# A change to a kernel

A Trainium2 kernel in Tile. Each change is traced through the code before it is run; then its result is given, and at the end why.

## The inputs

From the reference program:

~~~python
D_MODEL = 1024
BATCH = 1
SEQ = 128
DEPTH = 2
DEC_BATCH = 1
DEC_SEQ = 1024
PAST_LEN = 128
GRID_W = 64
BRANCH_W = 512
N_BRANCH = 3
SSM_P = 16
SSM_G = BRANCH_W // SSM_P
SSM_N = 64
N_DIR = 2
FOURIER_GROUPS = 4
FOURIER_C = BRANCH_W // FOURIER_GROUPS
HEAD_DIM = 64
N_HEADS = BRANCH_W // HEAD_DIM
N_KV = 2
KV_GROUP = N_HEADS // N_KV
KV_W = N_KV * HEAD_DIM
Q_BLOCK = 128
ROPE_THETA = 10000.0
EPS = 1e-6
DT_MIN = 1e-3
DT_MAX = 1e-1
SPLITS = (BRANCH_W, 2 * BRANCH_W, 3 * BRANCH_W, 4 * BRANCH_W, 5 * BRANCH_W,
          5 * BRANCH_W + KV_W, 5 * BRANCH_W + 2 * KV_W)
IN_WIDTH = 6 * BRANCH_W + 2 * KV_W
kernel_name = 'hybrid_s5_fnet_gqa_diffusion_step'
~~~

The reference program's inputs, by name, type and shape:

~~~text
x_prompt: float32 [1, 128, 1024]
x_sample: float32 [1, 1024, 1024]
cache_k: float32 [1, 2, 128, 2, 64]
cache_v: float32 [1, 2, 128, 2, 64]
state_ssm: float32 [1, 2, 2, 32, 64, 2]
c: float32 [1, 1024]
c_ctx: float32 [1024]
norm_g: float32 [2, 1024]
ada_w: float32 [2, 1024, 3072]
ada_b: float32 [2, 3072]
w_in: float32 [2, 1024, 3328]
ssm_a_re: float32 [2, 2, 32, 64]
ssm_a_im: float32 [2, 2, 32, 64]
ssm_log_dt: float32 [2, 2, 32]
ssm_b_re: float32 [2, 2, 32, 64, 16]
ssm_b_im: float32 [2, 2, 32, 64, 16]
ssm_c_re: float32 [2, 2, 32, 16, 64]
ssm_c_im: float32 [2, 2, 32, 16, 64]
ssm_d: float32 [2, 512]
glu_w: float32 [2, 512, 1024]
fnet_w: float32 [2, 512, 512]
q_gain: float32 [2, 64]
k_gain: float32 [2, 64]
w_branch: float32 [2, 3, 512, 1024]
merge_w: float32 [2, 1024, 3072]
merge_b: float32 [2, 3072]
w_out: float32 [2, 1024, 1024]
final_g: float32 [1024]
~~~

## The kernel

This version passes the check below. Parts that the changes do not touch are left out, as marked.

~~~python
import math
from contextlib import ExitStack, contextmanager
import numpy as np
import concourse.bass as bass
import concourse.tile as tile
from concourse import mybir
F = mybir.dt.float32
R = mybir.dt.float32r
AF = mybir.ActivationFunctionType
OP = mybir.AluOpType
AX = mybir.AxisListType
PSUM = bass.MemoryType.PSUM
DRAM = bass.MemoryType.DRAM
D = 1024
DEPTH = 2
SP = 128
SL = 1024
NT = SP + SL
BW = 512
KD = D // 128
HD = 64
NH = 8
NG = 32
SP_P = 16
NSTATE = 64
EPS = 1e-6
TS = [(0, 384), (384, 384), (768, 384)]
C_AIN, C_AG, C_FIN, C_FG, C_Q, C_KV, C_CG = 0, 512, 1024, 1536, 2048, 2560, 2816
TWO_PI = 2.0 * math.pi
MAGIC = 12582912.0
def _split12(a):
    a = np.ascontiguousarray(a, np.float32)
    bits = a.view(np.uint32).astype(np.uint64)
    hi = (((bits + 0x7FF + ((bits >> 12) & 1)) >> 12) << 12).astype(np.uint32).view(np.float32)
    return hi, (a - hi).astype(np.float32)
def shape_constants():
# ... lines 37 to 54 left out
    col = np.tile(np.arange(64), SL // 64).astype(np.float32)
# ... lines 56 to 66 left out
    k["sel"] = np.tile(np.eye(2, dtype=np.float32), (2, 1))
    return k
def drive(*gens):
    live = [[0.0, g, float(t)] for g, t in gens]
    while live:
        e = min(live, key=lambda x: x[0])
        try:
            e[0] += (next(e[1]) or 1.0) / e[2]
        except StopIteration:
            live.remove(e)
class Program:
    def __init__(self, ctx, tc, I, O, dbg=None):
        self.ctx, self.tc, self.nc, self.I, self.O, self.dbg = ctx, tc, tc.nc, I, O, dbg or {}
        self.perm = ctx.enter_context(tc.tile_pool(name="perm", bufs=1))
        self.ps = ctx.enter_context(tc.tile_pool(name="ps", bufs=1, space=PSUM))
        self.dp = ctx.enter_context(tc.tile_pool(name="dr", bufs=1, space=DRAM))
        self.hh, self.hl = {}, {}
    def sb(self, tag, shape, dtype=F, bufs=1, pool=None):
        return (pool or self.perm).tile(shape, dtype, name=tag, tag=tag, bufs=bufs)
    def jo(self):
        return self.sb("jo", [128, 384], bufs=3)
    def jt(self, src):
        t = self.sb("jt", [128, 384], bufs=3)
        self.dma(t, src)
        return t
    def pst(self, tag, shape=(128, 512), dtype=F):
        return self.ps.tile(list(shape), dtype, name=tag, tag=tag, bufs={"pd": 2, "pt": 2, "pv": 1, "pa": 1}[tag])
    def dma(self, out, in_):
        if in_.dtype == R:
            out, in_ = out.bitcast(F), in_.bitcast(F)
        return self.nc.sync.dma_start(out, in_)
    def debug(self, name, ap, sl=None):
        if name in self.dbg:
            o = self.dbg[name]
            self.dma(o if sl is None else o[sl], ap)
    def act(self, out, in_, func=AF.Copy, bias=None, scale=None, accum=None):
        kw = {}
        if bias is not None:
            kw["bias"] = bias
        if scale is not None:
            kw["scale"] = scale
        if accum is not None:
            kw["accum_out"] = accum
        return self.nc.scalar.activation(out, in_, func, **kw)
    def tt(self, out, a, b, op, e=None):
        return (e or self.nc.vector).tensor_tensor(out=out, in0=a, in1=b, op=op)
    def stt(self, out, a, s, b, op0, op1, e=None, accum=None):
        kw = {} if accum is None else {"accum_out": accum}
        return (e or self.nc.vector).scalar_tensor_tensor(out, a, s, b, op0=op0, op1=op1, **kw)
    def sub_pool(self, out, a, hi):
        return self.tt(out, a, hi.bitcast(F), OP.subtract, e=self.nc.gpsimd)
    def split_sb(self, hi, lo, src):
        self.act(hi, src)
        self.sub_pool(lo, src, hi)
    def split_ps(self, hi, lo, src):
        self.act(hi, src)
        self.tt(lo, src, hi.bitcast(F), OP.subtract)
    def mm3(self, out, w, x, first, last):
        self.mm(out, w[0], x[0], first, False)
        self.mm(out, w[0], x[1], False, False)
        self.mm(out, w[1], x[0], False, last)
    def mm(self, out, w, x, first=True, last=True, **kw):
        return self.nc.tensor.matmul(out, w, x, start=first, stop=last, **kw)
    def tr(self, out, in_, ident=None):
        i = self.ident if ident is None else ident
        n = in_.shape[0]
        return self.nc.tensor.transpose(out, in_, i[:n, :n])
    def setup(self):
        nc, I = self.nc, self.I
# ... lines 136 to 139 left out
        self.ones = self.sb("ones", [128, 1])
# ... lines 141 to 156 left out
        ps = self.pst("pv")
# ... lines 158 to 177 left out
        self.xT_d = [self.dp.tile([D, NT], F, name=f"xTd{l}") for l in range(DEPTH)]
    def vec_cols(self, v):
        st = self.sb("fgst", [8, 128], pool=self.xp)
        self.dma(st, v.rearrange("(k p) -> k p", p=128))
        ps = self.pst("pv")
        self.tr(ps[:, :8], st)
        col = self.sb("fg", [128, 8], pool=self.xp)
        self.act(col, ps[:, :8])
        return col
    def wload(self, ap):
        nk = ap.shape[0] // 128
        st = self.sb("wst", [128, 4, 128], bufs=4)
        self.dma(st[:, :nk], ap.rearrange("(k p) n -> p k n", p=128))
        return st, nk
    def wsplit(self, st, nk):
        hi = self.sb("whi", [128, 4, 128], R, bufs=3)
        lo = self.sb("wlo", [128, 4, 128], R, bufs=3)
        self.act(hi[:, :nk], st[:, :nk])
        self.tt(lo[:, :nk], st[:, :nk], hi[:, :nk].bitcast(F), OP.subtract, e=self.nc.gpsimd)
        return hi, lo
    def dense_start(self):
        self.blocks, self.units, self.uload, self.usplit, self.upos = [], [], {}, {}, 0
        self.nl = self.nsplit = 0
    def dense_add(self, blocks):
        for b in blocks:
            b["u"] = []
            for ap in b["w"]:
                b["u"].append(len(self.units))
                self.units.append(ap)
            self.blocks.append(b)
    def dense_ahead(self, u, la=3, sa=1):
        while self.nl < min(len(self.units), u + la + 1):
            self.uload[self.nl] = self.wload(self.units[self.nl])
            self.nl += 1
        while self.nsplit < min(len(self.units), u + sa + 1):
            self.usplit[self.nsplit] = self.wsplit(*self.uload.pop(self.nsplit))
            self.nsplit += 1
    def dense(self, n):
        for _ in range(n):
            b = self.blocks.pop(0)
            u0 = b["u"][0]
            nk = b["nk"]
            if b.get("pre"):
                b["pre"]()
            js = b.get("js", (0, 1, 2))
            for j in js:
                w = TS[j][1]
                ps = self.pst("pd")
                for k in range(nk):
                    u = u0 + k // 4
                    if k % 4 == 0:
                        self.dense_ahead(u)
                    hi, lo = self.usplit[u]
                    self.mm3(ps[:, :w], (hi[:, k % 4], lo[:, k % 4]), b["rhs"](k, j), k == 0, k == nk - 1)
                    if k % 4 == 3 and k < nk - 1:
                        yield 4 * 3 * 163
                b["evac"](j, ps[:, :w])
                if j == js[-1]:
                    for u in b["u"]:
                        self.usplit.pop(u)
                yield 4 * 3 * 163
    def ada_gen(self, l, pool, parts, bufs=3, first=False):
        I = self.I
        if l not in self.mods:
            mod = self.sb(f"mod{l}", [128, 24, 2])
            A = self.sb(f"modA{l}", [128, 8, 2])
# ... lines 244 to 247 left out
        def load(i):
            o, k = units[i]
            st = self.sb("aw", [128, 2, 512], bufs=bufs, pool=pool)
            self.dma(st, I["ada_w"][l, 256 * k:256 * k + 256, 512 * o:512 * o + 512].rearrange("(a p) n -> p a n", p=128))
            ld[i] = st
        for i in range(bufs - 1):
            load(i)
        for i, (o, k) in enumerate(units):
            if i + bufs - 1 < len(units):
                load(i + bufs - 1)
            if k == 0:
                ps = self.ps.tile([128, 3, 512], F, name="pa", tag="pa", bufs=1)[:, 0]
# ... lines 260 to 285 left out
    def load_x(self):
        I = self.I
        self.xtok = []
        for j in range(3):
            xt = self.sb(f"hl{j}", [128, KD, 384]).rearrange("p k n -> p (k n)").rearrange("p (t d) -> p t d", t=3)
            for t in range(3 * j, 3 * j + 3):
                src = (I["x_prompt"][0] if t == 0 else I["x_sample"][0]).rearrange("(c s) d -> s c d", s=8)
                self.dma(xt[:, t % 3], src if t == 0 else src[t - 1])
                self.xtok.append(xt[:, t % 3])
    def x_gen(self, xT, ssq):
        scr = self.sb("hh2", [128, KD, 384]).rearrange("p k n -> p (k n)")
        for t in range(9):
# ... lines 298 to 311 left out
    def ssq_alloc(self):
        return [self.sb(f"ssq{j}", [128, 384], pool=self.np_) for j in range(3)]
    def ssq_add(self, acc, j, k, x):
        if k == 0:
            self.act(acc[j], x, AF.Square)
        else:
            sq = self.sb("sq", [128, 384], bufs=2, pool=self.np_)
            self.act(sq, x, AF.Square)
            self.tt(acc[j], acc[j], sq, OP.add)
    def rstd_cols(self, ssq, n):
        ms = self.sb("ms", [128, 9], bufs=2)
        self.nc.vector.tensor_scalar(ms[:, :n], ssq, 1.0 / D, EPS, op0=OP.mult, op1=OP.add)
        r = self.sb("rs", [128, 9], bufs=2)
        self.tt(r[:, :n], ms[:, :n], self.half9[:, :n], OP.pow, e=self.nc.gpsimd)
        return r
    def rstd_rows(self, r, bufs=2):
        pb = self.pst("pt")
        for i in range(3):
            self.tr(pb[:, 128 * i:128 * i + 128], r[:, i:i + 1].to_broadcast([128, 128]))
        rb = self.sb("rb", [128, 384], bufs=bufs, pool=self.np_)
        self.act(rb, pb[:, :384])
        return rb
    def rstd_of(self, acc, j):
        ps = self.pst("pv")
        for i in range(3):
            self.mm(ps[:, i:i + 1], acc[j][:, 128 * i:128 * i + 128], self.ones)
        return self.rstd_rows(self.rstd_cols(ps[:, :3], 3))
    def h_tiles(self, js=(0, 1, 2)):
        for j in js:
            self.hh[j] = self.sb(f"hh{j}", [128, KD, 384], R)
            self.hl[j] = self.sb(f"hl{j}", [128, KD, 384], R)
    def h_unit(self, l, j, k, src, tmp, act_mod, pool_lo):
        A, B = self.mods[l]["A"], self.mods[l]["B"]
        for (o, w, c) in (((0, 128, 0), (128, 256, 1)) if j == 0 else ((0, 384, 1),)):
            if act_mod:
                self.act(tmp[:, o:o + w], src[:, o:o + w], AF.Identity, scale=A[:, k, c:c + 1], bias=B[:, k, c:c + 1])
            else:
                self.nc.vector.tensor_scalar(tmp[:, o:o + w], src[:, o:o + w], A[:, k, c:c + 1], B[:, k, c:c + 1],
                                             op0=OP.mult, op1=OP.add)
        self.act(self.hh[j][:, k], tmp)
        self.tt(self.hl[j][:, k], tmp, self.hh[j][:, k].bitcast(F), OP.subtract, e=self.nc.gpsimd if pool_lo else None)
    def xr_tile(self):
        return self.sb("xr", [128, 384], bufs=3, pool=self.np_)
    def h_gen(self, l, xT, acc, js):
        for j in js:
            self.h_tiles((j,))
            rb = self.rstd_of(acc, j)
            for k in range(KD):
                xr = self.xr_tile()
                self.tt(xr, xT[:, k, 384 * j:384 * j + 384], rb, OP.mult)
                self.h_unit(l, j, k, xr, xr, k % 2 == 0, False)
                yield 500
    def rb_first_gen(self, xT, ssq):
        r = self.rstd_cols(ssq, 9)
        self.rb = [self.rstd_rows(r[:, 3 * j:3 * j + 3], 3) for j in range(3)]
        self.h_tiles()
        self.xr0 = self.sb("xr0", [128, KD, 384], pool=self.xp)
        for k in range(KD):
            self.tt(self.xr0[:, k], xT[:, k, 0:384], self.rb[0], OP.mult)
            yield 500
    def h_first_gen(self, xT, js, ks):
        for j in js:
            for k in ks:
                xr = self.xr_tile()
                src = self.xr0[:, k] if j == 0 else xr
                if j > 0:
                    self.tt(xr, xT[:, k, 384 * j:384 * j + 384], self.rb[j], OP.mult)
                self.h_unit(0, j, k, src, xr, k % 2 == 0, k % 4 == 3)
                yield 500
    def rhs_h(self, k, j):
        return self.hh[j][:, k], self.hl[j][:, k]
    def colblk(self, w, c0, b, nk=8):
        return [w[512 * u:512 * u + 512, c0 + 128 * b:c0 + 128 * b + 128] for u in range(nk // 4)]
    def dma_rows(self, d, b, j, t, store):
        r = slice(128 * b, 128 * b + 128)
        if not isinstance(d, tuple):
            parts = [(d[r, 384 * j:384 * j + 384], t)]
        elif j == 0:
            parts = [(d[0][r], t[:, 0:128]), (d[1][r, 0:256], t[:, 128:384])]
        else:
            parts = [(d[1][r, 384 * j - 128:384 * j + 256], t)]
        for m, v in parts:
            self.dma(*((m, v) if store else (v, m)))
    def store_blocks(self, w, c0, nb, dst, func, rhs=None, nk=8):
        out = []
        for b in range(nb):
            def evac(j, ps, b=b):
                o = self.jo()
                self.act(o, ps, func)
                self.dma_rows(dst, b, j, o, True)
            out.append(dict(w=self.colblk(w, c0, b, nk), nk=nk, rhs=rhs or self.rhs_h, evac=evac))
        return out
    def ssm_setup_gen(self, l):
        nc, I, P = self.nc, self.I, self.gp
        V = nc.vector
        S = {}
        def small(n, shape=(128, 32), tmp=True):
            return self.sb("sst_" + n if tmp else "ss_" + n, list(shape), pool=P if tmp else self.ep if n == "EB" else self.sp)
        lam = {}
# ... lines 411 to 431 left out
        th, mag, kk, sn, sh = small("th"), small("mag"), small("kk"), small("sn"), small("sh")
# ... lines 433 to 436 left out
        V.tensor_scalar(kk, kk, MAGIC, None, op0=OP.subtract)
# ... lines 438 to 445 left out
        self.act(sh, th, AF.Sin, scale=0.5)
# ... lines 447 to 459 left out
        def cmul(orr, oi, ar, ai, br, bi, n):
            self.tt(t1[:, :n], ar, br, OP.mult)
            self.tt(t2[:, :n], ai, bi, OP.mult)
            self.tt(orr, t1[:, :n], t2[:, :n], OP.subtract)
            self.tt(t1[:, :n], ar, bi, OP.mult)
            self.tt(t2[:, :n], ai, br, OP.mult)
            self.tt(oi, t1[:, :n], t2[:, :n], OP.add)
# ... lines 467 to 528 left out
    def u_load(self, a_d, o):
        U = self.sb("ssU", [128, 8, 145], bufs=2, pool=self.gp)
        self.nc.vector.memset(U[:, :, 16:17], 0.0)
        r = slice(128 * o, 128 * o + 128)
        self.dma(U[:, :, 0:16], a_d[0][r].rearrange("(g p) (s c) -> (p s) g c", p=16, s=8))
        self.dma(U[:, :, 17:145], a_d[1][r].rearrange("(g p) (s c) -> (p s) g c", p=16, s=8))
        return U
    def outer(self, a, b, c, d, g0, tag):
        e4 = lambda x: x[:, g0:g0 + 4][:, :, None, :].to_broadcast([128, 4, 16, 8])
        f4 = lambda x: x[:, g0:g0 + 4, :, None].to_broadcast([128, 4, 16, 8])
        x = self.sb("ss_o" + tag, [128, 4, 16, 8], bufs=1, pool=self.gp)
        y = self.sb("ss_o2", [128, 4, 16, 8], bufs=1, pool=self.gp)
        self.tt(x, e4(a), f4(b), OP.mult)
        self.tt(y, e4(c), f4(d), OP.mult, e=self.nc.gpsimd)
        return x, y
    def state_gen(self, l, a_d):
# ... lines 545 to 550 left out
        for i in range(8):
# ... lines 552 to 558 left out
            BA = self.sb("ss_BA", [128, 2, 4, 128], bufs=1, pool=self.gp)
# ... lines 560 to 565 left out
            U = Us[i // 2]
            for q in range(4):
                g = g0 + q
                ps = self.pst("pv") if q % 2 else self.ps.tile([128, 3, 512], F, name="pa", tag="pa", bufs=1)[:, 0]
# ... lines 570 to 578 left out
    def scan_gen(self, l):
        S, H = self.S, self.H
        for k in range(128):
            n = 2 if k < 16 else 1
            if n == 2:
                cur, nxt = H[:, :, :, k:k + 18:17], H[:, :, :, k + 1:k + 19:17]
                AR = S["AR"][:, :, :, None].to_broadcast([128, 2, 32, 2])
                AI = S["AI"][:, :, :, None].to_broadcast([128, 2, 32, 2])
            else:
                cur, nxt = H[:, :, :, k + 17:k + 18], H[:, :, :, k + 18:k + 19]
                AR, AI = S["AR"][:, :, :, None], S["AI"][:, :, :, None]
# ... lines 590 to 599 left out
    def finals(self, l):
        H = self.H
        fin = self.sb("ss_fin", [128, 2, 32], pool=self.gp)
        self.act(fin, H[:, :, :, 16])
        o = self.sb("qk_sq", [32, 2, 64, 2], pool=self.gp)
        for r in range(2):
            ps = self.pst("pv")
            self.tr(ps[:32, :128], fin[:, r])
            self.act(o[:, :, :, r], ps[:32, :128].rearrange("g (d n) -> g d n", d=2))
        self.dma(self.O[4][0, l].rearrange("d g n r -> g d n r"), o)
    def ssm_out_gen(self, l, a_d, y_d):
        nc, S, H = self.nc, self.S, self.H
        tp_d = self.dp.tile([8, 128, 8, 128], F, name=f"tpd{l}")
        Er, Ei = S["EC"][:, 0], S["EC"][:, 1]
        Cr, Cn = S["Cre"], S["Cim"]
        CK = self.sb("ss_CK", [128, 2, 4, 15, 16], pool=self.gp)
        nc.vector.memset(CK, 0.0)
        ca, tp = {}, {}
        U = {}
        def prep(i):
            g0 = 4 * i
            CA = self.sb("ss_CA", [128, 2, 4, 16, 8], bufs=2, pool=self.gp)
# ... lines 622 to 637 left out
            KV = self.sb("ss_KV", [128, 240], bufs=2, pool=self.gp)
# ... lines 639 to 644 left out
            T = self.sb("ss_TP", [128, 4, 16, 8], bufs=2, pool=self.gp)
# ... lines 646 to 651 left out
        for i in range(8):
# ... lines 653 to 658 left out
            if i % 2 == 0:
                Y = self.sb("ss_Y", [128, 8, 145], bufs=1, pool=self.gp)
            for q in range(4):
                g = g0 + q
                if q % 2 == 0:
                    pp = self.pst("pv") if q else self.ps.tile([128, 3, 512], F, name="pa", tag="pa", bufs=1)[:, 0]
# ... lines 665 to 679 left out
    def qkv_tables(self, l):
        nc, I, P = self.nc, self.I, self.gp
# ... lines 682 to 685 left out
        CG = self.sb("qk_CG", [128, 2, 8, 64], pool=P)
        SG = self.sb("qk_SG", [128, 2, 8, 64], pool=P)
# ... lines 688 to 696 left out
    def qkv_gen(self, l, qs_d, k_d, v_d, halves):
        nc, I, P = self.nc, self.I, self.gp
        w = I["w_in"][l]
        g, CG, SG = self.qkt
        for half in halves:
            c0 = C_Q + 384 * (1 - half)
            W = [[self.sb(f"qkW{u}{p}", [128, 4, 384], R, pool=P) for p in range(2)] for u in range(2)]
# ... lines 704 to 715 left out
            def post(t, ps):
                sq = self.sb("qk_j", [128, 64], bufs=1, pool=P)
                ss = self.sb("qk_ss", [128, 8], bufs=2, pool=P)
                for h in range(nh):
                    self.act(sq, ps[:, 64 * h:64 * h + 64], AF.Square, accum=ss[:, h:h + 1])
                nc.vector.tensor_scalar(ss[:, :nh], ss[:, :nh], 1.0 / HD, EPS, op0=OP.mult, op1=OP.add)
                rs = self.sb("qk_rs", [128, 8], bufs=2, pool=P)
                self.tt(rs[:, :nh], ss[:, :nh], self.half[:, :nh], OP.pow, e=nc.gpsimd)
                return rs
            def post2(t, ps, rs):
# ... lines 726 to 760 left out
                def tail():
                    pa = self.ps.tile([128, 3, 512], R, name="pa", tag="pa", bufs=1)
                    for f in fin:
                        f(pa[:, 2])
                    for h in range(0, nq, 4):
                        m = min(4, nq - h)
                        pT = pa[:, h // 4]
                        for i in range(m):
                            self.tr(pT[:, 128 * i:128 * i + 128], qt[:, h + i].rearrange("p a e -> p (a e)"), self.identr)
                        qo = self.sb("qk_qo", [128, 4, 128], R, bufs=2, pool=P)
                        self.act(qo[:, :m], pT[:, :128 * m].bitcast(F).rearrange("p (h n) -> p h n", n=128))
                        self.dma(qs_d[hq0 + h:hq0 + h + m, :, 128 * t:128 * t + 128].rearrange("h p n -> p h n"), qo[:, :m])
# ... lines 773 to 799 left out
        yield 400
    def v_split(self, vf, t, v_d):
        vv = self.sb("qk_vv", [128, 2, 2, 64], R, bufs=2, pool=self.gp)
        v3 = vf.rearrange("p (k e) -> p k e", e=64)
        self.act(vv[:, :, 0], v3)
        self.tt(vv[:, :, 1], v3, vv[:, :, 0].bitcast(F), OP.subtract)
        self.dma(v_d[:, :, t].rearrange("k p c -> p k c"), vv.rearrange("p k a e -> p k (a e)"))
    def k_split(self, k3, t, k_d):
        P = self.gp
        kk = self.sb("qk_kk", [128, 2, 2, 2, 64], R, bufs=2, pool=P)
        kb = k3[:, :, None, :].to_broadcast([128, 2, 2, 64])
        self.act(kk[:, 0], kb)
        self.tt(kk[:, 1], kb, kk[:, 0].bitcast(F), OP.subtract)
        def tail(pT):
            for a in range(2):
                for kv in range(2):
                    self.tr(pT[:, 128 * (2 * kv + a):128 * (2 * kv + a) + 128], kk[:, a, kv].rearrange("p u e -> p (u e)"), self.identr)
            ko = self.sb("qk_qo", [128, 4, 128], R, bufs=2, pool=P)
            self.act(ko, pT.bitcast(F).rearrange("p (h n) -> p h n", n=128))
            self.dma(k_d[:, :, :, 128 * t:128 * t + 128].rearrange("k a p n -> p (k a) n"), ko)
        return tail
    def fnet_tables(self):
        self.dftl = [self.sb(f"fn_t{i}", [128, 4, 512], R, pool=self.gp) for i in range(4)]
        for i in range(4):
            self.nc.gpsimd.dma_start(self.dftl[i], self.I["dft_l"][i])
        self.dftc = self.sb("dftc", [128, 256], pool=self.gp)
        self.dma(self.dftc, self.I["dft_c"])
        self.dftp = self.sb("dftp", [128, 256], pool=self.gp)
        self.dma(self.dftp, self.I["dft_p"])
        self.alt = self.sb("fn_alt", [128, 513], pool=self.gp)
        self.dma(self.alt, self.I["alt"].to_broadcast([128, 513]))
    def fnet_gen(self, l, f_d, zf):
        nc, P = self.nc, self.gp
        V = nc.vector
        for g in range(4):
            X = self.sb("fn_X", [128, NT], bufs=2, pool=P)
            self.dma(X, f_d[128 * g:128 * g + 128, :])
            EO = self.sb("fn_EO", [128, 1026], bufs=1, pool=P)
            E, O = EO[:, 0:514], EO[:, 514:1026]
# ... lines 839 to 848 left out
            AB = self.sb("fn_AB", [128, 2, 8, 128], R, bufs=1, pool=P)
# ... lines 850 to 864 left out
            pq = self.ps.tile([128, 3, 512], F, name="pa", tag="pa", bufs=1)
# ... lines 866 to 871 left out
            for a in range(2):
                self.mm(pq[:, 2, 0:128], ABp[:, 128 * a:128 * a + 128], self.dftp[:, 128 * a:128 * a + 128], a == 0, a == 1)
            Z = self.sb("fn_X", [128, NT], bufs=2, pool=P)
            Q = self.sb("fn_Q", [128, 512], bufs=1, pool=P)
            self.act(Q, pq[:, 1])
            Pp = self.sb("fn_s", [128, 513], bufs=1, pool=P)[:, 0:512]
            self.stt(Pp, self.alt[:, 0:512], c2[:, 0:1], pq[:, 0], OP.mult, OP.add)
            self.act(Z[:, 0:128], pq[:, 2, 0:128])
            self.tt(Z[:, 256:640], Pp[:, 0:384], Q[:, 0:384], OP.subtract)
            self.tt(Z[:, 1151:767:-1], Pp[:, 0:384], Q[:, 0:384], OP.add)
            self.tt(Z[:, 128:192], Pp[:, 384:448], Q[:, 384:448], OP.subtract)
            self.tt(Z[:, 255:192:-1], Pp[:, 385:448], Q[:, 385:448], OP.add)
            self.tt(Z[:, 640:704], Pp[:, 448:512], Q[:, 448:512], OP.subtract)
            self.tt(Z[:, 767:703:-1], Pp[:, 448:512], Q[:, 448:512], OP.add)
            V.tensor_copy(Z[:, 192:193], c2[:, 1:2])
            for hf in range(2):
                s = slice(576 * hf, 576 * hf + 576)
                self.split_sb(zf[:, 0, g, s], zf[:, 1, g, s], Z[:, s])
            self.debug(f"Z{l}", Z, slice(128 * g, 128 * g + 128))
            yield 600
    def softmax(self, src, n, P):
        nc, G = self.nc, self.gp
        mx = self.sb("at_mx", [128, 4], bufs=4, pool=G)
        m3 = len(src.shape) == 3
        nc.vector.tensor_reduce(out=mx[:, 0:1], in_=src, axis=AX.XY if m3 else AX.X, op=OP.max, negate=True)
        dst = P[:, :n].rearrange("p (a b) -> p a b", a=3) if m3 else P[:, :n]
        self.act(dst, src, AF.Exp, bias=mx[:, 0:1], accum=mx[:, 1:2])
        nc.vector.reciprocal(mx[:, 2:3], mx[:, 1:2])
        nc.vector.tensor_scalar(P[:, :n], P[:, :n], mx[:, 2:3], None, op0=OP.mult)
    def pv_out(self, pv, n, dst):
        t = self.sb("at_t", [64, 256], bufs=1, pool=self.gp)
        self.act(t[:, :n], pv[64:128, :n])
        self.tt(dst, pv[0:64, :n], t[:, :n], OP.add)
    def attn_gen(self, l, qs_d, k_d, v_d, sgc_d, zc_d):
        G = self.gp
        KV, Q, Y, PT = {}, {}, {}, {}
        def load_k(kv):
            KV["k", kv] = self.sb("at_K", [128, 2, 1280], R, pool=G)
            self.dma(KV["k", kv], k_d[kv].rearrange("a p n -> p a n"))
        def load_v(kv):
            KV["v", kv] = self.sb("at_V", [128, 10, 128], R, pool=G)
            self.dma(KV["v", kv], v_d[kv])
        def load_q(h):
            Q[h] = self.sb("at_Q", [128, NT], R, bufs=2, pool=G)
            self.dma(Q[h], qs_d[h])
        def scores(i):
            h, s = i
            K = KV["k", h // 4]
            ps = self.ps.tile([128, 3, 512], F, name="pa", tag="pa", bufs=1)
            for j in range(3):
                for a in range(2):
                    self.mm(ps[:, j, :384], Q[h][:, 128 + 128 * s:256 + 128 * s], K[:, a, 128 + 384 * j:512 + 384 * j], a == 0, a == 1)
            P = self.sb("at_P", [128, 1152], bufs=2, pool=G)
            self.softmax(ps[:, :, :384], 1152, P)
            return P
        def trans(i, P):
            h, s = i
            if s % 2 == 0:
                PT[h, s // 2] = [self.sb(f"at_PT{a}", [128, 9, 256], R, pool=G) for a in range(2)]
            T = PT[h, s // 2]
            c = 128 * (s % 2)
            for b in range(0, 9, 3):
                pt = self.pst("pt")
                for k in range(3):
                    self.tr(pt[:, 128 * k:128 * k + 128], P[:, 128 * (b + k):128 * (b + k) + 128])
                self.split_ps(T[0][:, b:b + 3, c:c + 128], T[1][:, b:b + 3, c:c + 128], pt[:, :384].rearrange("p (k n) -> p k n", n=128))
        def pvm(h, p):
            T = PT.pop((h, p))
            Vt = KV["v", h // 4]
            pv = self.pst("pv")
            n = 0
            for a in range(2):
                for k in range(9):
                    self.mm(pv[:, :256], Vt[:, 1 + k], T[a][:, k], n == 0, n == 17)
                    n += 1
            self.pv_out(pv, 256, Y[h // 2][64 * (h % 2):64 * (h % 2) + 64, 128 + 256 * p:384 + 256 * p])
        def prompt(h):
            K, Vt = KV["k", h // 4], KV["v", h // 4]
            ps = self.pst("pt")
            for a in range(2):
                self.mm(ps[:, :128], Q[h][:, 0:128], K[:, a, 0:128], a == 0, a == 1)
            P = self.sb("at_P", [128, 1152], bufs=2, pool=G)
# ... lines 954 to 956 left out
            T = self.sb("at_PTp", [128, 2, 128], R, bufs=1, pool=G)
# ... lines 958 to 962 left out
        def finish(hb):
            y = Y.pop(hb)
            for j in range(3):
                s = slice(384 * j, 384 * j + 384)
                sg = self.jt(sgc_d[128 * hb:128 * hb + 128, s])
                z = self.jo()
                self.tt(z, y[:, s], sg, OP.mult)
                self.dma(zc_d[128 * hb:128 * hb + 128, s], z)
        items = [(h, s) for h in range(NH) for s in range(8)]
        Ps = {}
# ... lines 973 to 989 left out
                    load_q(h + 1)
                Ps[x] = scores(items[x])
                yield 6 * 163
            if x >= 3 and x % 2 == 1:
                h, s = items[x - 3]
                pvm(h, s // 2)
                if h % 2 == 1 and s == 6:
                    finish(h // 2)
                yield 18 * 109
            if 1 <= x <= n:
                trans(items[x - 1], Ps.pop(x - 1))
                yield 9 * 109
    def zload_gen(self, z_d, zf):
        for b in range(4):
            for j in range(3):
                s = slice(384 * j, 384 * j + 384)
                t = self.sb("jt", [128, 384], bufs=3)
                self.dma_rows(z_d, b, j, t, False)
                self.split_sb(zf[:, 0, b, s], zf[:, 1, b, s], t)
            yield 1
    @contextmanager
    def pool(self, attr, l, sfx=""):
        with self.tc.tile_pool(name=f"{attr}{sfx}{l}", bufs=1) as p:
            setattr(self, attr, p)
            yield
    def run_all(self, g):
        for _ in g:
            pass
    def some(self, g, n):
        for _ in range(n):
            yield next(g)
    def run_some(self, g, n):
        for _ in range(n):
            next(g, None)
    def open_ssm(self, l):
        self.spool, self.epool = ExitStack(), ExitStack()
        self.spool.enter_context(self.pool("sp", l))
        self.epool.enter_context(self.pool("ep", l))
    def layer(self, l, cs):
        nc, I = self.nc, self.I
        w_in = I["w_in"][l]
        dt_ = lambda n, shape, ty=F: self.dp.tile(list(shape), ty, name=f"{n}{l}")
        f_d, za_d, zb_d, zc_d = (dt_(n, (512, NT)) for n in ("fd", "zad", "zbd", "zcd"))
        a_d, y_d = ((dt_(n + "p", (512, SP)), dt_(n + "l", (512, SL))) for n in ("ad", "yd"))
        sg_d = [dt_(f"sgd{i}_", (512, NT)) for i in range(3)]
        qs_d = dt_("qsd", (8, 128, NT), R)
        k_d = dt_("kd", (2, 2, 128, 1280), R)
        v_d = dt_("vd", (2, 128, 10, 128), R)
        t_d = [dt_(f"td{i}_", (D, NT)) for i in range(2)]
        self.dense_start()
        def zrhs(zf):
            return lambda k, j: (zf()[:, 0, k, 384 * j:384 * j + 384], zf()[:, 1, k, 384 * j:384 * j + 384])
        zt = {}
        def rows(d, b, j):
            return d[128 * b:128 * b + 128, 384 * j:384 * j + 384]
        def th_tile(tag="th", bufs=3):
            return self.sb(tag, [128, 384], bufs=bufs, pool=self.gp)
# ... lines 1047 to 1050 left out
                def evb(j, ps, th=th):
                    th[j] = th_tile()
                    self.act(th[j], ps, AF.Tanh, scale=0.5)
                def eva(j, ps, b=b, th=th):
                    sg = self.jt(rows(sg_d[0], b, j))
                    o = self.jo()
                    self.stt(o, th.pop(j), 1.0, ps, OP.add, OP.mult)
                    self.stt(o, o, 0.5, sg, OP.mult, OP.mult)
                    self.dma(rows(za_d, b, j), o)
# ... lines 1060 to 1063 left out
        def fw_blocks():
            out = []
            for b in range(4):
                def ev(j, ps, b=b):
                    sg = self.jt(rows(sg_d[1], b, j))
                    o = self.jo()
                    self.tt(o, ps, sg, OP.mult)
                    self.dma(rows(zb_d, b, j), o)
                out.append(dict(w=self.colblk(I["fnet_w"][l], 0, b, 4), nk=4, rhs=zrhs(lambda: zt["f"]), evac=ev))
            return out
        def gate_block(n, b, th):
            def ev(j, ps):
                t = self.jo() if "d" in th else th_tile("thc", 24) if n == 2 else th_tile()
                self.act(t, ps, AF.Tanh, bias=self.hmb[l][:, 8 * n + b:8 * n + b + 1], scale=0.5)
                if "d" in th:
                    self.dma(rows(th["d"], b, j), t)
                else:
                    th[j] = t
            return dict(w=self.colblk(I["merge_w"][l], 1024 * n, b), nk=8, rhs=self.rhs_h, evac=ev)
        def proj_block(n, b, th, key):
            def ev(j, ps):
                t = self.jt(rows(th["d"], b, j)) if "d" in th else th.pop(j)
                pt = self.jt(rows(t_d[n - 1], b, j)) if n > 0 else None
                o = self.jo()
                self.stt(o, t, 1.0, ps, OP.add, OP.mult)
                if n > 0:
                    self.tt(o, o, pt, OP.add)
                if n < 2:
                    self.dma(rows(t_d[n], b, j), o)
                else:
                    self.act(self.mh[j][:, b], o, scale=0.5)
                    self.stt(self.ml[j][:, b], o, 0.5, self.mh[j][:, b].bitcast(F), OP.mult, OP.subtract)
            return dict(w=self.colblk(I["w_branch"][l, n], 0, b, 4), nk=4, rhs=zrhs(lambda: zt[key]), evac=ev)
        def merge_blocks(n, key):
            out = []
            for b in range(8):
                th = {}
                out += [gate_block(n, b, th), proj_block(n, b, th, key)]
            return out
        thc = [{} for _ in range(8)]
        tha = {"d": dt_("tha", (D, NT))}
        G = self.mods[l]["G"]
        nx = {}
        def out_blocks(js):
            out = []
            for b in range(8):
                def ev(j, ps, b=b):
                    xo = nx["x"]
                    xi = self.jt(rows(self.xT_d[l], b, j))
                    for (o, w, c) in (((0, 128, 0), (128, 256, 1)) if j == 0 else ((0, 384, 1),)):
                        s = slice(384 * j + o, 384 * j + o + w)
                        self.stt(xo[:, b, s], ps[:, o:o + w], G[:, b, c:c + 1], xi[:, o:o + w], OP.mult, OP.add)
                    s = slice(384 * j, 384 * j + 384)
                    self.ssq_add(nx["acc"], j, b, xo[:, b, s])
                    if j == js[-1] and l + 1 < DEPTH:
                        s = slice(384 * js[0], 384 * j + 384)
                        self.dma(self.xT_d[l + 1][128 * b:128 * b + 128, s], xo[:, b, s])
                out.append(dict(w=self.colblk(I["w_out"][l], 0, b), nk=8, js=js,
                                rhs=lambda k, j: (self.mh[j][:, k], self.ml[j][:, k]), evac=ev))
            return out
        self.dense_add(self.store_blocks(w_in, C_AIN, 4, a_d, AF.Copy))
        self.dense_add(self.store_blocks(w_in, C_FIN, 4, f_d, AF.Copy))
        self.dense_add(self.store_blocks(w_in, C_AG, 4, sg_d[0], AF.Silu))
        self.dense_add(self.store_blocks(w_in, C_FG, 4, sg_d[1], AF.Silu))
        self.dense_add(self.store_blocks(w_in, C_CG, 4, sg_d[2], AF.Silu))
        self.dense_add([gate_block(0, b, tha) for b in range(5)])
        self.dense_add(glu_blocks())
# ... lines 1131 to 1139 left out
        with self.spool:
            with self.epool:
                if l == 0:
                    with self.pool("gp", l, "s"):
                        drive((self.dense(4), 62), (self.ssm_setup_gen(l), 2))
                else:
                    run(self.dense(4))
                if l == 0:
                    for k in range(KD):
                        self.dma(self.xT_d[0][128 * k:128 * k + 128, :], self.xT0[:, k])
                with self.pool("gp", l, "m"):
                    drive((self.dense(4), 47), (self.state_gen(l, a_d), 30))
            with self.pool("gp", l, "q"):
                self.qkt = self.qkv_tables(l)
                def qkv():
                    yield from self.qkv_gen(l, qs_d, k_d, v_d, (0,))
                    yield from self.qkv_gen(l, qs_d, k_d, v_d, (1,))
                q = qkv()
                self.run_some(q, 6)
                drive((self.scan_gen(l), 103), (self.dense(9), 106))
                drive((q, 78), (self.dense(2), 24))
            with self.pool("gp", l, "o"):
                drive((self.dense(5), 59), (self.ssm_out_gen(l, a_d, y_d), 31))
        with self.pool("gp", l, "u"):
            zt["y"] = self.sb("A1", [128, 2, 4, NT], R)
            run(self.dense(1))
            run(self.zload_gen(y_d, zt["y"]))
            drive((self.dense(8), 47), (self.ada_gen(l, self.gp, (4, 5)), 8))
        with self.pool("gp", l, "f"):
            self.fnet_tables()
            zt["f"] = self.sb("A1", [128, 2, 4, NT], R)
            drive((self.dense(3), 35), (self.fnet_gen(l, f_d, zt["f"]), 40))
            run(self.dense(4))
        with self.pool("gp", l, "a"):
            zt["a"] = self.sb("A1", [128, 2, 4, NT], R)
            run(self.zload_gen(za_d, zt["a"]))
            def merges():
                yield from self.dense(8)
                zt["b"] = self.sb("A1", [128, 2, 4, NT], R)
                yield from self.zload_gen(zb_d, zt["b"])
                yield from self.dense(16)
            drive((merges(), 188), (self.attn_gen(l, qs_d, k_d, v_d, sg_d[2], zc_d), 200))
        with self.pool("gp", l, "c"):
            zt["c"] = self.sb("A1", [128, 2, 4, NT], R)
            run(self.zload_gen(zc_d, zt["c"]))
            run(self.dense(8))
            self.h_tiles()
            self.mh, self.ml = dict(self.hh), dict(self.hl)
            run(self.dense(8))
        if l + 1 < DEPTH:
            self.open_ssm(l + 1)
        self.np_ = cs.enter_context(self.tc.tile_pool(name=f"np{l}", bufs=1))
        nx["x"] = self.sb("A1", [128, KD, NT])
        nx["acc"] = self.ssq_alloc()
        if l + 1 < DEPTH:
            with self.pool("gp", l + 1, "s"):
                drive((self.dense(8), 62), (self.ssm_setup_gen(l + 1), 2), (self.ada_gen(l + 1, self.np_, (2, 0, 3, 1)), 15))
        else:
            run(self.dense(8))
        if l + 1 < DEPTH:
            side = self.h_gen(l + 1, nx["x"], nx["acc"], (0, 1))
        else:
            self.xp = cs.enter_context(self.tc.tile_pool(name="xp2", bufs=1))
            self.fgain = self.vec_cols(I["final_g"])
            side = self.final_gen(nx["x"], nx["acc"], (0, 1))
        drive((self.dense(8), 31), (side, 20))
        for nm, dd in (("ad", a_d), ("yd", y_d), ("fd", f_d), ("zad", za_d), ("zbd", zb_d), ("zcd", zc_d), ("sgd0", sg_d[0]), ("td1", t_d[1])):
            if isinstance(dd, tuple):
                self.debug(f"{nm}{l}", dd[0], (slice(None), slice(0, SP)))
                self.debug(f"{nm}{l}", dd[1], (slice(None), slice(SP, NT)))
            else:
                self.debug(f"{nm}{l}", dd)
        return nx["x"], nx["acc"]
    def final_gen(self, xT, acc, js):
        nc = self.nc
        yp = self.O[0][0].rearrange("(c s) d -> s c d", s=8)
        ys = self.O[1][0].rearrange("(c s) d -> s c d", s=8)
        gf = self.fgain
        for j in js:
            rb = self.rstd_of(acc, j)
            yo = [self.sb("yo", [128, D], bufs=3, pool=self.xp) for _ in range(3)]
            for h in range(2):
                yt = []
                for k in range(4):
                    kk = 4 * h + k
                    y = self.sb("yt", [128, 384], bufs=6, pool=self.xp)
                    self.stt(y, xT[:, kk, 384 * j:384 * j + 384], gf[:, kk:kk + 1], rb, OP.mult, OP.mult)
                    yt.append(y)
                yield 2000
                for i in range(3):
                    ps = self.pst("pt")
                    for k in range(4):
                        self.tr(ps[:, 128 * k:128 * k + 128], yt[k][:, 128 * i:128 * i + 128])
                    if i == 1:
                        nc.vector.tensor_copy(yo[i][:, 512 * h:512 * h + 512], ps)
                    else:
                        self.act(yo[i][:, 512 * h:512 * h + 512], ps)
                    yield 4 * 109
            for i in range(3):
                t = 3 * j + i
                if t == 0:
                    for s in range(8):
                        self.dma(yp[s], yo[i][16 * s:16 * s + 16])
                else:
                    self.dma(ys[t - 1], yo[i])
    def run(self):
        self.open_ssm(0)
        with ExitStack() as cs:
            self.np_ = cs.enter_context(self.tc.tile_pool(name="np", bufs=1))
            self.xp = cs.enter_context(self.tc.tile_pool(name="xp", bufs=1))
            self.setup()
            self.load_x()
            self.xT0 = xT = self.sb("A1", [128, KD, NT])
            ssq = self.sb("ssqt", [128, 9], pool=self.xp)
            ada = self.ada_gen(0, self.xp, (2, 0, 3, 1), 4, True)
            next(ada)
            self.run_all(self.x_gen(xT, ssq))
            rb = self.rb_first_gen(xT, ssq)
            head = self.h_first_gen(xT, [0, 1, 2], range(0, 4))
            for i, _ in enumerate(ada):
                if i >= 8:
                    self.run_some(rb if i < 16 else head, 1)
            self.run_all(rb)
            self.run_all(head)
            self.run_all(self.h_first_gen(xT, [0, 1, 2], range(4, 8)))
        for l in range(DEPTH):
            for j in range(3):
                self.debug(f"hh{l}", self.hh[j].bitcast(F), (slice(None), slice(None), slice(384 * j, 384 * j + 384)))
            with ExitStack() as cs:
                xT, acc = self.layer(l, cs)
                if l + 1 < DEPTH:
                    self.run_all(self.h_gen(l + 1, xT, acc, (2,)))
                else:
                    self.run_all(self.final_gen(xT, acc, (2,)))
_INS = ["x_prompt", "x_sample", "cache_k", "cache_v", "state_ssm", "c", "c_ctx", "norm_g", "ada_w", "ada_b", "w_in",
        "ssm_a_re", "ssm_a_im", "ssm_log_dt", "ssm_b_re", "ssm_b_im", "ssm_c_re", "ssm_c_im", "ssm_d", "glu_w", "fnet_w",
        "q_gain", "k_gain", "w_branch", "merge_w", "merge_b", "w_out", "final_g"]
_OUTS = [(1, 128, 1024), (1, 1024, 1024), (1, 2, 128, 2, 64), (1, 2, 128, 2, 64), (1, 2, 2, 32, 64, 2)]
def kernel(**inputs):
    import concourse.bacc as bacc
    from concourse.bass_utils import run_bass_kernel_spmd
    nc = bacc.Bacc("TRN2", target_bir_lowering=False, num_devices=1)
    arrays, I = {}, {}
    named = [(n, np.ascontiguousarray(inputs[n])) for n in _INS]
    named += [("k_" + n, np.ascontiguousarray(a, np.float32)) for n, a in shape_constants().items()]
    for n, a in named:
        arrays[f"in_{n}_dram"] = a
        I[n.removeprefix("k_") if n.startswith("k_") and n not in _INS else n] = nc.dram_tensor(
            f"in_{n}_dram", a.shape, mybir.dt.from_np(a.dtype), kind="ExternalInput").ap()
    O = [nc.dram_tensor(f"out_{i}_dram", s, F, kind="ExternalOutput").ap() for i, s in enumerate(_OUTS)]
# ... lines 1290 to 1294 left out
~~~

## The check

Each version is built for the chip and then run in the instruction-level simulator with its race detector on. The run must end, and the outputs must be finite and agree with the reference within bounds. A version can fail by a data race, a semaphore race, a deadlock, NaN or inf, wrong values, a read of memory that it has not written, or a refusal by the build. The simulator fills memory that was never written with NaN and refuses most reads of bytes that still belong to an earlier tile. Tile gives a tile its slot at its first write; tiles of one tag take their slots in the order in which the code first writes them, while other ready work may be reordered; a deadlock over slots is found when the kernel is built.

## Change 1, to the kernel above

~~~diff
--- before.py
+++ after.py
@@ -907,10 +907,13 @@
         KV, Q, Y, PT = {}, {}, {}, {}
         def load_k(kv):
             KV["k", kv] = self.sb("at_K", [128, 2, 1280], R, pool=G)
-            self.dma(KV["k", kv], k_d[kv].rearrange("a p n -> p a n"))
+            for a in range(2):
+                for c in range(0, 1280, 640):
+                    self.dma(KV["k", kv][:, a, c:c + 640], k_d[kv, a, :, c:c + 640])
         def load_v(kv):
             KV["v", kv] = self.sb("at_V", [128, 10, 128], R, pool=G)
-            self.dma(KV["v", kv], v_d[kv])
+            for c in range(0, 10, 5):
+                self.dma(KV["v", kv][:, c:c + 5], v_d[kv, :, c:c + 5])
         def load_q(h):
             Q[h] = self.sb("at_Q", [128, NT], R, bufs=2, pool=G)
             self.dma(Q[h], qs_d[h])
@@ -999,13 +1002,14 @@
             if 1 <= x <= n:
                 trans(items[x - 1], Ps.pop(x - 1))
                 yield 9 * 109
-    def zload_gen(self, z_d, zf):
-        for b in range(4):
-            for j in range(3):
+    def zload_gen(self, z_d, zf, dve=True):
+        for j in range(3):
+            for b in range(4):
                 s = slice(384 * j, 384 * j + 384)
                 t = self.sb("jt", [128, 384], bufs=3)
                 self.dma_rows(z_d, b, j, t, False)
-                self.split_sb(zf[:, 0, b, s], zf[:, 1, b, s], t)
+                self.act(zf[:, 0, b, s], t)
+                self.tt(zf[:, 1, b, s], t, zf[:, 0, b, s].bitcast(F), OP.subtract, e=None if dve else self.nc.gpsimd)
             yield 1
     @contextmanager
     def pool(self, attr, l, sfx=""):
@@ -1115,6 +1119,17 @@
                         self.stt(xo[:, b, s], ps[:, o:o + w], G[:, b, c:c + 1], xi[:, o:o + w], OP.mult, OP.add)
                     s = slice(384 * j, 384 * j + 384)
                     self.ssq_add(nx["acc"], j, b, xo[:, b, s])
+                    if l + 1 == DEPTH:
+                        self.act(xo[:, b, s], xo[:, b, s], AF.Identity, scale=self.fgain[:, b:b + 1])
+                        if j == 2:
+                            if b == 0:
+                                pa = self.ps.tile([128, 3, 512], F, name="pa", tag="pa", bufs=1)
+                                self.tail = [[pa[:, i]] for i in range(3)]
+                            elif b == 4:
+                                for i, tag in enumerate(("pt", "pt", "pv")):
+                                    self.tail[i].append(self.pst(tag))
+                            for i in range(3):
+                                self.tr(self.tail[i][b // 4][:, 128 * (b % 4):128 * (b % 4) + 128], xo[:, b, 768 + 128 * i:896 + 128 * i])
                     if j == js[-1] and l + 1 < DEPTH:
                         s = slice(384 * js[0], 384 * j + 384)
                         self.dma(self.xT_d[l + 1][128 * b:128 * b + 128, s], xo[:, b, s])
@@ -1171,14 +1186,16 @@
             drive((self.dense(3), 35), (self.fnet_gen(l, f_d, zt["f"]), 40))
             run(self.dense(4))
         with self.pool("gp", l, "a"):
+            attn = self.attn_gen(l, qs_d, k_d, v_d, sg_d[2], zc_d)
+            self.run_some(attn, 4)
             zt["a"] = self.sb("A1", [128, 2, 4, NT], R)
             run(self.zload_gen(za_d, zt["a"]))
             def merges():
                 yield from self.dense(8)
                 zt["b"] = self.sb("A1", [128, 2, 4, NT], R)
-                yield from self.zload_gen(zb_d, zt["b"])
+                yield from self.zload_gen(zb_d, zt["b"], False)
                 yield from self.dense(16)
-            drive((merges(), 188), (self.attn_gen(l, qs_d, k_d, v_d, sg_d[2], zc_d), 200))
+            drive((merges(), 188), (attn, 200))
         with self.pool("gp", l, "c"):
             zt["c"] = self.sb("A1", [128, 2, 4, NT], R)
             run(self.zload_gen(zc_d, zt["c"]))
@@ -1189,6 +1206,9 @@
         if l + 1 < DEPTH:
             self.open_ssm(l + 1)
         self.np_ = cs.enter_context(self.tc.tile_pool(name=f"np{l}", bufs=1))
+        if l + 1 == DEPTH:
+            self.xp = cs.enter_context(self.tc.tile_pool(name="xp2", bufs=1))
+            self.fgain = self.vec_cols(I["final_g"])
         nx["x"] = self.sb("A1", [128, KD, NT])
         nx["acc"] = self.ssq_alloc()
         if l + 1 < DEPTH:
@@ -1199,10 +1219,8 @@
         if l + 1 < DEPTH:
             side = self.h_gen(l + 1, nx["x"], nx["acc"], (0, 1))
         else:
-            self.xp = cs.enter_context(self.tc.tile_pool(name="xp2", bufs=1))
-            self.fgain = self.vec_cols(I["final_g"])
             side = self.final_gen(nx["x"], nx["acc"], (0, 1))
-        drive((self.dense(8), 31), (side, 20))
+        drive((self.dense(8), 31), (side, 20 if l + 1 < DEPTH else 12))
         for nm, dd in (("ad", a_d), ("yd", y_d), ("fd", f_d), ("zad", za_d), ("zbd", zb_d), ("zcd", zc_d), ("sgd0", sg_d[0]), ("td1", t_d[1])):
             if isinstance(dd, tuple):
                 self.debug(f"{nm}{l}", dd[0], (slice(None), slice(0, SP)))
@@ -1214,34 +1232,29 @@
         nc = self.nc
         yp = self.O[0][0].rearrange("(c s) d -> s c d", s=8)
         ys = self.O[1][0].rearrange("(c s) d -> s c d", s=8)
-        gf = self.fgain
         for j in js:
-            rb = self.rstd_of(acc, j)
-            yo = [self.sb("yo", [128, D], bufs=3, pool=self.xp) for _ in range(3)]
-            for h in range(2):
-                yt = []
-                for k in range(4):
-                    kk = 4 * h + k
-                    y = self.sb("yt", [128, 384], bufs=6, pool=self.xp)
-                    self.stt(y, xT[:, kk, 384 * j:384 * j + 384], gf[:, kk:kk + 1], rb, OP.mult, OP.mult)
-                    yt.append(y)
-                yield 2000
-                for i in range(3):
-                    ps = self.pst("pt")
-                    for k in range(4):
-                        self.tr(ps[:, 128 * k:128 * k + 128], yt[k][:, 128 * i:128 * i + 128])
-                    if i == 1:
-                        nc.vector.tensor_copy(yo[i][:, 512 * h:512 * h + 512], ps)
+            ps = self.pst("pd" if j == 2 else "pv")
+            for i in range(3):
+                self.mm(ps[:, i:i + 1], acc[j][:, 128 * i:128 * i + 128], self.ones)
+            r = self.rstd_cols(ps[:, :3], 3)
+            yield 2000
+            for i in range(3):
+                yo = self.sb("yo", [128, D], bufs=3, pool=self.xp)
+                t = 3 * j + i
+                for h in range(2):
+                    c = slice(512 * h, 512 * h + 512)
+                    if j == 2:
+                        pt = self.tail[i][h]
                     else:
-                        self.act(yo[i][:, 512 * h:512 * h + 512], ps)
+                        pt = self.pst("pt")
+                        for k in range(4):
+                            self.tr(pt[:, 128 * k:128 * k + 128], xT[:, 4 * h + k, 128 * t:128 * t + 128])
+                    if h == 0:
+                        self.act(yo[:, c], pt, AF.Identity, scale=r[:, i:i + 1])
+                    else:
+                        nc.vector.tensor_scalar(yo[:, c], pt, r[:, i:i + 1], None, op0=OP.mult)
+                    self.dma((yp if t == 0 else ys[t - 1])[..., c], yo[:, c])
                     yield 4 * 109
-            for i in range(3):
-                t = 3 * j + i
-                if t == 0:
-                    for s in range(8):
-                        self.dma(yp[s], yo[i][16 * s:16 * s + 16])
-                else:
-                    self.dma(ys[t - 1], yo[i])
     def run(self):
         self.open_ssm(0)
         with ExitStack() as cs:
~~~

### Trace

1. The hunks in order.
   - `load_k`, `load_v`: one load becomes four and two; tags `at_K`, `at_V`.
   - `zload_gen`: loop order becomes j outer; subtract goes to Vector or GpSimd by flag; tag `jt`.
   - `ev` in `out_blocks`, last layer: in-place gain on `xo`. At j == 2 it transposes into a 3-bank `pa`, and from b == 4 into two `pt` tiles and one `pv`, kept in `self.tail`.
   - Attention pool: four attention steps run before the `za_d` load.
   - `xp2` and `fgain` move ahead of `A1`.
   - `drive` weight of the side generator: 20 becomes 12 in the last layer.
   - `final_gen`: no `yt`; transposes straight from `xT`, scales on evacuation, stores halves; for j == 2 reads `self.tail`.

2. `load_k`. `k_d` is (2, 2, 128, 1280), so `k_d[kv, a, :, c:c + 640]` is [128, 640], as is `KV["k", kv][:, a, c:c + 640]`. c takes 0 and 640, a takes 0 and 1, so all 2560 columns are written. For V, c = 0 and 5 give [128, 5, 128] on each side. `self.dma` bitcasts both sides when `in_.dtype == R`. Coverage is complete.

3. `zload_gen`. Twelve (b, j) pairs are still visited, now 4 per j with 3 yields. `dma_rows` handles a tuple with j == 0 as columns 0:128 and 128:384, which suits `y_d`. Both engine choices read and write SBUF only, so GpSimd never meets PSUM. The hi value is read by the subtract after the activation wrote it, and Tile orders that pair. No fault here.

4. Could four early attention steps block the load of `za_d`? The visible steps use `at_*` tags, `pa` and `pt`. A prompt step is partly left out, as is the head of the main loop, so the exact first four steps cannot be followed. The generator object carries on in `drive`, so its state is continuous. Nothing printed makes those steps consume something produced later by `merges`.

5. Does the in-place gain spoil the sum of squares? `self.ssq_add(nx["acc"], j, b, xo[:, b, s])` stands before `self.act(xo[:, b, s], ..., scale=self.fgain[:, b:b + 1])`, so the squares see ungained values. `final_gen` then applies only r. Per column, gain in the transposed-from layout is per partition, and rstd after transposition is per partition (token). The algebra equals the old product. `self.fgain` is set before the last layer's first out block runs, by the moved `vec_cols`.

6. Output stores. For t == 0 the destination is `yp[..., c]`, shape [8, 16, 512], and the source [128, 512]. Would differing ranks be refused? `load_x` in the passing kernel does the mirrored copy, `self.dma(xt[:, t % 3], src ...)` with src [8, 16, 1024] against [128, 1024], and the order s then c matches partition 16s + c. The values land correctly, and the store direction has the same element order.

7. Now the slots. `pst` gives `pt` 2 slots and `pv` 1. The tail takes both `pt` slots at b == 4, and their only readers are in `final_gen` for j == 2, called after `drive` returns. Does the side generator ask for `pt` after the tail does? Its j = 0 and j = 1 passes need six `pt` tiles each. `drive` must be run by hand.

8. Dense side. The omitted lines hide how the out blocks are added, but `side` needs sums 0 and 1 complete and the last layer's final call handles j = 2, so the driven eight blocks have js = (2,). With nk = 8 each yields 1956 after k = 3 and 1956 after the evacuation. Divided by 31, a step costs 63.10. Step n starts at (n − 1) × 63.10. The evacuation of block b lies in step 2b + 2; for b = 0 that is step 2 at 63.1, for b = 4 step 10 at 567.9, for b = 7 step 16 at 946.5.

9. Side generator, weight 12. A 2000 yield costs 166.67, a 436 yield 36.33.
   - Step 1 at 0: `pv`, rstd for j = 0.
   - Steps 2 to 7 at 166.67 up to 348.33: six `pt` tiles of j = 0.
   - Step 8 at 384.67: `pv` and rstd for j = 1.
   - Step 9 at 551.33: `pt` for j = 1, i = 0, h = 0; next time 587.67.
   - The dense entry is at 567.9, the smaller, so dense step 10 goes first: b == 4, the tail's `pt`, `pt`, `pv`, first written by `self.tr(self.tail[i][b // 4]...)`.
   - Step 10 at 587.67: `pt` for j = 1, i = 0, h = 1.
   
   So five side `pt` tiles follow the two tail tiles in first-write order. The margin is wide: the side ends at 769.3, some 200 past the tail's allocation.

10. Could the scheduler reorder itself out of that? The side tile for (1, 0, h = 1) needs a `pt` slot, and both are held by `tail[0][1]` and `tail[1][1]`. `tail[0][1]` is released by the `tensor_scalar` of j = 2, i = 0, h = 1, which writes the half of the same `yo` tile that h = 0 first wrote. Tag `yo` has 3 slots, taken in first-write order: j = 0 takes three, j = 1 takes three, then j = 2, i = 0 likely reuses the slot of j = 1, i = 0. That slot is freed only after the second half of j = 1, i = 0 is written and stored, and that half comes from the waiting `pt` tile. The ring closes: `pt` waits for tail, tail's reader waits for `yo`, `yo` waits for `pt`. `yo` tiles of j = 1, i = 1 and 2 also have to be first written before it, and they need `pt` too.

11. Other tags at this point. The tail's `pv` comes after the side's `pv` at step 8, and nothing in the side asks for `pv` afterwards. The sum for j = 2 uses `pd`, which dense has freed by then. `pa` was last used by attention and is free when the tail takes it at b == 0. Only `pt` jams.

12. Weighing. Loads, z splits, gain and stores trace clean as far as printed. The slot ring in step 10 follows from fixed Python tracing order, not from timing on the chip, so every schedule meets it, and it is expected to surface while the kernel is built, before any value is computed. Forecast: a deadlock over the `pt` and `yo` slots in the last layer.

Verdict before the run: it deadlocks (chance of passing: 4 in 100).

### Result

The version deadlocked.

~~~text
DeadlockException: Deadlock detected!
Tile pt_29419 (needed by I-29420, InstMatmult from kernel.py::133) is waiting for a slot of tag 'pt' (without tag= or offset=, a tile's tag is its name) of pool 'ps' (bufs=2); all of that tag's slots are held by pt_29413, pt_29414.
If the tiles on a line above must be live at the same time, raise bufs= for their tag or give some of them another tag.
  line 1303, in kernel: with tile.TileContext(nc) as tc, ExitStack() as ctx:
~~~

## Trying a fix

Steps 9 and 10 found this: `pt_29413` and `pt_29414` are the tail's two tiles in pool `ps` (bufs=2), and `pt_29419` is the side's next one. Side weight 12 set it off. A repair must place all twelve side `pt` tiles before dense step 10.

~~~diff
--- before.py
+++ after.py
@@ -1221,5 +1221,5 @@
         else:
             side = self.final_gen(nx["x"], nx["acc"], (0, 1))
-        drive((self.dense(8), 31), (side, 20 if l + 1 < DEPTH else 12))
+        drive((self.dense(8), 31), (side, 20))
         for nm, dd in (("ad", a_d), ("yd", y_d), ("fd", f_d), ("zad", za_d), ("zbd", zb_d), ("zcd", zc_d), ("sgd0", sg_d[0]), ("td1", t_d[1])):
             if isinstance(dd, tuple):
~~~

At weight 20 the side's yields cost 100 and 21.8. Its twelve `pt` tiles fall at 100 to 209 and at 330.8 to 439.8, and it ends at 461.6, before the tail at 567.9. No `pt` request then stands between the tail and its readers. The order still rests on the weights, with js = (2,) likely for the driven blocks. Wrong values that the deadlock hid are the remaining risk, a small one. Chance of passing: 88 in 100.

The patched version passed the check.

The pass confirms that with the side's weight back at 20 the build finishes and the outputs agree; it was not run on a chip. The patch cures the fault and gives up only the weight of 12. "A repair must place all twelve side `pt` tiles before dense step 10" is too strong: that is sufficient, but another order could also serve. That js = (2,) rests on left-out lines, as the forecast says.

## Why change 1 failed

The deciding rule comes from the check's description: tiles of one tag are first written in the order in which the code writes them. When every slot of a tag is held by a tile whose last reader depends on a later tile of that tag, no slot comes free. Before the change the lines were safe because each `pt` tile of `final_gen` was filled and evacuated at once, and none was kept in `self.tail` while the side generator asked for more.

On a chip. The build stops while the instructions are being ordered, so no program exists and nothing reaches a chip.

The trace in hindsight. The forecast was right. Steps 9 and 10 decided it: recounted, the entries 551.33, 567.9 and 587.67 hold, as do one side `pt` tile of `j == 1` before the tail and five after. The message settles which two tiles hold both slots, and by its line 133 that the waiter is a transpose; that the holders are the tail's follows from their adjacent ids, since among the printed lines of the last layer's end only the tail takes two `pt` tiles with no instruction between them.

Step 4 lists "`at_*` tags, `pa` and `pt`", which is incomplete: the printed `pvm` also takes `pv`, and `finish` takes `jt` and `jo`. This did not bear on the verdict. Step 4 rested on left-out lines of `attn_gen`, and step 8 inferred `js = (2,)` from left-out lines; the tile ids agree with it. The pass of the patched version settles the doubts on loads, splits, gain and stores for this check.

To carry over. When a change keeps tiles of a shared tag live across interleaved generators, step the interleaver by its real weights and count which tiles of that tag are first written after the held ones, then see whether the held tiles leave them no slot and whether the holders' readers depend on them.
